# A change to a kernel

A Trainium2 kernel in Tile. Each change is traced through the code before it is run; then its result is given, and at the end why.

## The inputs

From the reference program:

~~~python
D_MODEL = 1024
BATCH = 1
SEQ = 512
DEPTH = 2
MIX_WIDTH = 2 * D_MODEL
RET_WIDTH = MIX_WIDTH // 4
SSD_WIDTH = MIX_WIDTH // 2
FOX_WIDTH = MIX_WIDTH // 4
RET_HEAD_DIM = 128
RET_HEADS = RET_WIDTH // RET_HEAD_DIM
SSD_HEAD_DIM = 64
SSD_HEADS = SSD_WIDTH // SSD_HEAD_DIM
SSD_GROUPS = 2
SSD_STATE = 128
CONV_K = 4
CONV_DIM = SSD_WIDTH + 2 * SSD_GROUPS * SSD_STATE
FOX_HEAD_DIM = 64
FOX_HEADS = FOX_WIDTH // FOX_HEAD_DIM
CHUNK = 128
Q_BLOCK = 128
ROPE_BASE = 10000.0
EPS = 1e-6
IN_SIZES = (RET_WIDTH, RET_WIDTH, RET_WIDTH, RET_WIDTH,
            CONV_DIM, SSD_HEADS, SSD_WIDTH,
            FOX_WIDTH, FOX_WIDTH, FOX_WIDTH, FOX_WIDTH,
            FOX_HEADS)
N_IN = sum(IN_SIZES)
IN_OFFSETS = tuple(int(v) for v in np.cumsum(IN_SIZES)[:-1])
HEAD_DIM = 64
N_A_LAYERS = DEPTH // 2
N_B_LAYERS = DEPTH - N_A_LAYERS
MEM_LEN = 256
MEM_HEADS = 4
MEM_W = MEM_HEADS * HEAD_DIM
RWKV_HEADS = (D_MODEL - MEM_W) // HEAD_DIM
RWKV_W = RWKV_HEADS * HEAD_DIM
def setup_inputs(seed=0):
    out = dict(first_inputs(seed))
    for name, value in second_inputs(seed + 1).items():
        if name != "x":
            out[name + "_2"] = value
    return out
def setup_inputs(seed=0):
    import zlib
    import numpy as np
    out = dict(_drawn_inputs(seed))
    spreads = {}
    factors = {'norm_g': 4.22,
     'conv_b': 5.12,
     'ssd_norm_g': 6.94,
     'b_forget': 2.754,
     'ffn_pre_norm_2': 4.432,
     'mix_norm_2': 3.249,
     'ffn_post_norm_2': 5.507,
     'mem_norm_2': 8.0,
     'mem_q_norm_2': 8.0,
     'mem_k_norm_2': 8.0,
     'a_w_up_2': 4.86,
     'a_a0_2': 3.374,
     'a_kk_scale_2': 56.28,
     'a_k_a_2': 5.947,
     'a_lnx_g_2': 36.013,
     'a_lnx_b_2': 64.0,
     'b_q_norm_2': 8.0,
     'kv_norm_2': 8.0,
     'kv_k_norm_2': 8.0,
     'rel_bias_2': 13.362}
    for name, (base, spread) in spreads.items():
        noise = np.random.default_rng([zlib.crc32(name.encode()), seed]).standard_normal(out[name].shape)
        drawn = base * np.exp(spread * noise) if base else spread * noise
        out[name] = __import__('jax').numpy.asarray(drawn.astype(out[name].dtype))
    for name, factor in factors.items():
        out[name] = (out[name] * factor).astype(out[name].dtype)
    return out
~~~

## The kernel

This version passes the check below. Parts that the changes do not touch are left out, as marked.

~~~python
import math
from contextlib import ExitStack, contextmanager
from itertools import chain, islice
import numpy as np
import concourse.bass as bass
import concourse.tile as tile
from concourse import mybir
F32 = mybir.dt.float32
F32R = mybir.dt.float32r
BF16 = mybir.dt.bfloat16
I32 = mybir.dt.int32
AF = mybir.ActivationFunctionType
ALU = mybir.AluOpType
AX = mybir.AxisListType
P = 128
T = 512
NT = T // P
D = 1024
KD = D // P
FF = 2816
KF = FF // P
NEG = -1e30
RW = 768
NRT = RW // P
HD = 64
NW = (4, 2, 2)
NBA, NBB = 11, 9
IV = 1.0
DP = 2.2
DP2 = 1.0
EO = 3
def _t5_bucket(dist):
    max_exact = 16
    d_f = np.maximum(dist, 1).astype(np.float32)
    large = max_exact + (
        np.log(d_f / np.float32(max_exact)) / np.float32(math.log(2048 / max_exact)) * np.float32(16)
    ).astype(np.int32)
    large = np.minimum(large, 31)
    return np.where(dist < max_exact, dist, large)
_CST = [("ident", P), ("caus", P), ("negm", P), ("rwm", P), ("sel", P), ("bd", P), ("freq", 1)]
CST_OFF = {}
# ... lines 42 to 45 left out
CST_W = _o
UW = 896
# ... lines 48 to 60 left out
    half = 64
# ... lines 62 to 81 left out
_VEC = []
# ... lines 83 to 88 left out
VEC_OFF = {}
# ... lines 90 to 93 left out
VEC_W = _o
def _cols(v):
    return np.asarray(v).reshape(-1, P).T
def _mt(w):
    k, m = w.shape
    return np.ascontiguousarray(w.reshape(k // P, P, m // P, P).transpose(2, 1, 0, 3))
def _tm(w):
    k, n = w.shape
    return np.ascontiguousarray(w.reshape(k // P, P, n).transpose(1, 0, 2))
# ... lines 103 to 178 left out
class Prog:
    def __init__(self, tc, a, out, ctx, upto=99):
        self.tc, self.nc, self.a, self.out, self.upto = tc, tc.nc, a, out, upto
        self.sb = ctx.enter_context(tc.tile_pool(name="sb", bufs=1))
        self.dp = ctx.enter_context(tc.tile_pool(name="dp", bufs=1, space=bass.MemoryType.DRAM))
        self.n = 0
        self.ph = self.pph = None
        self.nt, self.np, self.cur = {}, {}, "G"
    @contextmanager
    def phase(self, name, t, p):
        old = self.ph, self.pph, self.nt, self.np, self.cur
        with self.tc.tile_pool(name=name, bufs=1) as self.ph, \
                self.tc.tile_pool(name=name + "_p", bufs=1, space=bass.MemoryType.PSUM) as self.pph:
            self.nt, self.np, self.cur = t, p, "G"
            yield
        self.ph, self.pph, self.nt, self.np, self.cur = old
    def weave(self, *streams):
        live = [[n, g, 0.0, c * v] for n, g, c, v in streams]
        while live:
            z = min(live, key=lambda x: x[2] / x[3])
            self.cur = z[0]
            try:
                next(z[1])
                z[2] += 1
            except StopIteration:
                live.remove(z)
        self.cur = "G"
    def name(self, s):
        self.n += 1
        return f"{s}_{self.n}"
    def own(self, s, shape=None, bufs=1, tag=None, dt=F32):
        return self.ph.tile(shape or [P, T], dt, name=self.name(s), tag=tag or s, bufs=bufs)
    def xsp(self, s="xs", dt=F32, shape=None):
        return self.sb.tile(shape or [P, T], dt, name=self.name(s), tag="xs", bufs=16)
    def xr(self, s="X", dt=F32, shape=None):
        return self.sb.tile(shape or [P, T], dt, name=self.name(s), tag="xr", bufs=KD)
    def tmp(self, s="t", dt=F32, shape=None):
        c = self.cur
        if isinstance(self.nt[c], str):
            c = self.nt[c]
        return self.own(s, shape, self.nt[c], "t" + c, dt)
    def small(self, s, shape, bufs=2, dt=F32):
        return self.sb.tile(shape, dt, name=self.name(s), tag=s, bufs=bufs)
    def keep(self, s, shape, dt=F32):
        return self.sb.tile(shape, dt, name=s, tag=s, bufs=1)
    def ps(self):
        self.np["n"] = n = self.np.get("n", 0) + 1
        return self.pw(self.np.get("dense", ("ps",))[n % len(self.np.get("dense", ("ps",)))])
    def pw(self, tag=None):
        tag = tag or "p" + self.cur
        if isinstance(self.np[tag], str):
            tag = self.np[tag]
        return self.pph.tile([P, T], F32, name=self.name(tag), tag=tag, bufs=self.np[tag])
    def tt(self, o, x, y, op):
        self.nc.vector.tensor_tensor(o, x, y, op=op)
    def mul(self, o, x, y):
        self.tt(o, x, y, ALU.mult)
    def add(self, o, x, y):
        self.tt(o, x, y, ALU.add)
    def sub(self, o, x, y):
        self.tt(o, x, y, ALU.subtract)
    def ts(self, o, x, s1, op0, s2=None, op1=None):
        if op1 is None:
            self.nc.vector.tensor_scalar(o, x, s1, None, op0=op0)
        else:
            self.nc.vector.tensor_scalar(o, x, s1, s2, op0=op0, op1=op1)
    def stt(self, o, x, s, y, op0, op1):
        self.nc.vector.scalar_tensor_tensor(o, x, s, y, op0=op0, op1=op1)
    def act(self, o, x, f, bias=None, scale=None, accum=None):
        kw = {}
        if bias is not None:
            kw["bias"] = bias
        if scale is not None:
            kw["scale"] = scale
        if accum is not None:
            kw["accum_out"] = accum
        self.nc.scalar.activation(o, x, f, **kw)
    def copy(self, o, x):
        self.nc.scalar.copy(o, x)
    def vcopy(self, o, x):
        self.nc.vector.tensor_copy(o, x)
    def mm(self, o, l, r, start=True, stop=True):
        self.nc.tensor.matmul(o, l, r, start=start, stop=stop)
    def tr(self, o, x):
        n = x.shape[0]
        self.nc.tensor.transpose(o, x, self.ident[0:n, 0:n])
    def mm3(self, o, wh, wl, xh, xl, start, stop):
        self.mm(o, wh, xh, start, False)
        self.mm(o, wh, xl, False, False)
        self.mm(o, wl, xh, False, stop)
    def vec(self, n, i=0, w=1):
        o = VEC_OFF[n][0] + i
        return self.vecs[:, o:o + w]
    def cst(self, n):
        o, w = CST_OFF[n]
        return self.csts[:, o:o + w]
    def wsplit(self, src):
        n, m = src.shape[1], src.shape[2]
        raw = self.sb.tile([P, n, m], F32, name=self.name("raw"), tag="raw", bufs=NW[0])
        self.nc.sync.dma_start(raw, src)
        hi = self.sb.tile([P, n, m], F32R, name=self.name("whi"), tag="whi", bufs=NW[1])
        self.copy(hi, raw)
        lo = self.sb.tile([P, n, m], F32R, name=self.name("wlo"), tag="wlo", bufs=NW[2])
        self.sub(lo, raw, hi.bitcast(F32))
        return hi, lo
    def split(self, hi, lo, x, g=None):
        if g is None:
            self.copy(hi, x)
            self.sub(lo, x, hi.bitcast(F32))
        else:
            self.act(hi, x, AF.Copy, scale=g)
            self.stt(lo, x, g, hi.bitcast(F32), ALU.mult, ALU.subtract)
    def newx(self):
        return [(self.xsp("xh", F32R), self.xsp("xl", F32R)) for _ in range(KD)]
    def fm(self, w, xs, ps=None, start=True, stop=True):
        if ps is None:
            ps = self.ps()
        nk = w.shape[1]
        for c in range(0, nk, 8):
            n = min(8, nk - c)
            wh, wl = self.wsplit(w[:, c:c + n])
            for k in range(n):
                h, l = xs[c + k]
                self.mm3(ps[:, 0:h.shape[-1]], wh[:, k], wl[:, k], h, l, start and c + k == 0, stop and c + k == nk - 1)
        return ps
    def tok(self, x, out, strided=False):
        nt = x.shape[-1] // P
        pt = self.pw()
        for c in range(nt):
            self.tr(pt[:, c * P:(c + 1) * P], x[:, c::nt] if strided else x[:, c * P:(c + 1) * P])
        self.copy(out, pt[:, 0:nt * P].rearrange("p (c x) -> p c x", c=nt))
    def rsqrt(self, x, shape):
        y = self.small("rsy", shape, 3)
        t = self.small("rst", shape, 2)
        yi, xi = y.bitcast(I32), x.bitcast(I32)
        self.ts(yi, xi, 1, ALU.logical_shift_right)
        self.ts(yi, yi, -1, ALU.mult, 0x5F3759DF, ALU.add)
        for _ in range(3):
            self.mul(t, y, y)
            self.stt(t, t, -0.5, x, ALU.mult, ALU.mult)
            self.stt(y, t, 1.5, y, ALU.add, ALU.mult)
        return y
    def sumsq(self, acc, x, first, g=None):
        if first:
            self.act(acc, x, AF.Square, scale=g)
        else:
            n = x.shape[-1]
            sq = self.tmp("sq")
            self.act(sq[:, 0:n], x, AF.Square, scale=g)
            self.add(acc, acc, sq[:, 0:n])
    def stat(self, k, final=False):
        if k == 0:
            self.acc = self.small("acc", [P, T], 1)
        self.sumsq(self.acc, self.X[k], k == 0)
        if final:
            if k == 0:
                self.accf = self.xsp("accf")
            self.sumsq(self.accf, self.X[k], k == 0, self.vec("final", k))
    def norm_rb(self):
        self.rb = self.bcast(self.rstd_tok(self.acc, self.col_d, 1e-6))
# ... lines 339 to 341 left out
        ps = self.pw()
# ... lines 343 to 351 left out
    def rstd_tok(self, acc, col, eps):
        nt = acc.shape[-1] // P
        ps = self.pw()
        for c in range(nt):
            self.mm(ps[:, c:c + 1], acc[:, c * P:(c + 1) * P], col)
        ms = self.small("ms", [P, NT], 2)
        self.ts(ms[:, 0:nt], ps[:, 0:nt], eps, ALU.add)
        return self.rsqrt(ms[:, 0:nt], [P, nt])
    def bcast_ps(self, tok):
        nt = tok.shape[-1]
        ps = self.pw()
        for c in range(nt):
            self.tr(ps[:, c * P:(c + 1) * P], tok[:, c:c + 1].to_broadcast([P, P]))
        return ps[:, 0:nt * P]
    def bcast(self, tok, out=None):
        ps = self.bcast_ps(tok)
        if out is None:
            out = self.small("rb", [P, T], 1)
        o = out[:, 0:ps.shape[-1]]
        self.copy(o, ps)
        return o
    def head_rstd(self, sqs, eps, nt, floor=None):
        n = len(sqs)
        ps = self.pw()
        for i, s in enumerate(sqs):
            for c in range(nt):
                o = (c * n + i) * 2
                self.mm(ps[:, o:o + 2], s[:, c * P:(c + 1) * P], self.bd2)
        w = nt * n * 2
        ms = self.small("hms", [P, 64], 2)
        self.ts(ms[:, 0:w], ps[:, 0:w], eps, ALU.add)
        y = self.rsqrt(ms[:, 0:w], [P, w])
        return y.rearrange("p (c i h) -> p c i h", c=nt, i=n)
    def head_bcast(self, y, tag=None):
        nt = y.shape[1]
        ps = self.pw(tag)
        yb = self.tmp("yb", shape=[P, nt, 2, HD])
        self.copy(yb, y.unsqueeze(3).to_broadcast([P, nt, 2, HD]))
        for c in range(nt):
            self.tr(ps[:, c * P:(c + 1) * P], yb[:, c].rearrange("p h x -> p (h x)"))
        return ps
    def setup(self):
# ... lines 394 to 415 left out
        self.xd = self.dp.tile([KD, P, T], F32, name="xd", tag="xd")
    def memkv(self, l, blk):
        nc, a = self.nc, self.a
        mem = [self.tmp("mem", shape=[P, 2, 256]) for _ in range(4)]
        for i in range(4):
            nc.sync.dma_start(mem[i], a["mem"][:, 2 * i:2 * i + 2])
        mt = [mem[k // 2][:, k % 2] for k in range(KD)]
        acc = self.own("macc", [P, 256])
        for k in range(KD):
            self.sumsq(acc, mt[k], k == 0)
        rb = self.bcast(self.rstd_tok(acc, self.col_d, 1e-6), self.own("memrb", [P, 256]))
        xs = []
        for k in range(KD):
            t = blk("memh", F32R, [P, 2, 256])
            self.split(t[:, 0], t[:, 1], mt[k], self.vec(f"memg{l}", k))
            xs.append((t[:, 0], t[:, 1]))
        yield
        gk = self.small("gk", [P, 1])
        self.stt(gk, self.vec(f"mk{l}"), 0.125, self.vec(f"mq{l}"), ALU.mult, ALU.mult)
        self.mk = kt = (self.kvp if l else self.mp).tile([P, 2, 256], F32, name=f"mkT{l}", tag="mkT")
        self.mv = v = (self.kvp if l else self.mp).tile([P, 2, 256], F32, name=f"mv{l}", tag="mv")
        sqs = []
        for m in range(2):
            ps = self.fm(a[f"mwkv{l}"][m], xs)
            self.mul(kt[:, m], ps[:, 0:256], rb)
            sq = self.tmp("sq", shape=[P, 256])
            self.act(sq, kt[:, m], AF.Square)
            sqs.append(sq)
            yield
        y = self.head_rstd(sqs, 1e-6, 2)
        for m in range(2):
            ps = self.fm(a[f"mwkv{l}"][2 + m], xs)
            vt = self.tmp("vt", shape=[P, 256])
            self.mul(vt, ps[:, 0:256], rb)
            self.tok(vt, v[:, :, m * P:(m + 1) * P])
            pb = self.head_bcast(y[:, :, m])
            self.stt(kt[:, m], kt[:, m], gk, pb[:, 0:256], ALU.mult, ALU.mult)
            yield
# ... lines 454 to 479 left out
    def silu2(self, out, ps):
        th = self.tmp("th")
        self.act(th, ps, AF.Tanh, scale=0.5)
        self.stt(out, th, 1.0, ps, ALU.add, ALU.mult)
    def modulation(self, l):
# ... lines 485 to 494 left out
        for part in (1, 0, 2):
            acc = self.own("macc", [P, 1024])
            for k in range(KD):
                w = self.sb.tile([P, 1024], F32, name=self.name("wad"), tag="raw", bufs=NW[0])
# ... lines 499 to 510 left out
    def mixer(self, l, xold, last):
        nc, a = self.nc, self.a
        X = self.X
# ... lines 514 to 528 left out
        xs = self.newx()
# ... lines 530 to 534 left out
        W = a[f"win{l}"]
# ... lines 536 to 539 left out
        def attn():
            for i in range(4):
                yield from self.fox(l, i, W, xs)
            for h in range(4):
                yield from self.retention(l, h, W, xs)
# ... lines 545 to 548 left out
        WO = a[f"wout{l}"]
# ... lines 550 to 552 left out
        new = []
# ... lines 554 to 575 left out
    def ssd(self, l, W, xs):
        nc, a = self.nc, self.a
        bA = lambda s, shape=None: self.own(s, shape, NBA, "bA")
        ps = self.fm(W[0], xs)
# ... lines 580 to 608 left out
        self.drow = drow = self.dp.tile([24, T], F32, name=f"drow{l}", tag=f"drow{l}")
# ... lines 610 to 629 left out
        def conv(m, i, o):
            ps = self.fm(W[m], xs)
            u = self.own("u", [P, T + 4], 2, "pad")
            nc.gpsimd.memset(u[:, 0:3], 0.0)
            self.copy(u[:, 3:T + 3], ps)
            y, th = self.tmp("cv"), self.tmp("th")
            self.act(y, ps, AF.Identity, scale=cw[:, 36 + i:37 + i], bias=cw[:, 48 + i:49 + i])
            for k in (2, 1, 0):
                self.stt(y, u[:, k:k + T], cw[:, 12 * k + i:12 * k + i + 1], y, ALU.mult, ALU.add)
            self.act(th, y, AF.Tanh)
            self.stt(o, th, 1.0, y, ALU.add, ALU.mult)
            return o
        acc2 = self.own("acc2")
        for g in range(2):
# ... lines 644 to 668 left out
            S = [None]
# ... lines 670 to 686 left out
            for i in range(4):
# ... lines 688 to 691 left out
                for hh in range(2):
# ... lines 693 to 697 left out
                    M = self.tmp("M", shape=[P, NT, P])
# ... lines 699 to 784 left out
    def rot(self, ps, o):
        t = self.tmp("rt")
        self.copy(t[0:HD], ps[HD:P])
        self.copy(t[HD:P], ps[0:HD])
        self.mul(o, ps, self.cos)
        self.mul(t, t, self.sin)
        self.add(o, o, t)
# ... lines 792 to 801 left out
        rv = bB("rv", [P, NT, P])
# ... lines 803 to 831 left out
    def norm_gain(self, g):
        xs = self.newx()
        for k in range(KD):
            self.split(*xs[k], self.X[k], g(k))
        return xs
    def norm_whole(self, g):
        self.norm_rb()
        xs = self.newx()
        for k in range(KD):
            t = self.tmp("h")
            self.stt(t, self.X[k], self.vec(g, k), self.rb, ALU.mult, ALU.mult)
            self.split(*xs[k], t)
        return xs
    def ffn(self, l, nm, first=False, spill=False, final=False, stat=True, hook=None):
        X, a = self.X, self.a
        if first:
            fg = self.small("fg", [P, 8])
            self.mul(fg, self.vec("final", 0, 8), self.vec(f"{nm}{l}", 0, 8))
            xs = self.norm_gain(lambda k: fg[:, k:k + 1])
            self.norm_rb2()
        else:
            xs = self.norm_gain(lambda k: self.vec(f"{nm}{l}", k))
            if stat:
                self.norm_rb()
        rb = self.rb
        W1, W2 = a[f"{nm}1_{l}"], a[f"{nm}2_{l}"]
        for half in range(2):
            hs = []
            for m in range(half * KF // 2, (half + 1) * KF // 2):
                p0 = self.fm(W1[m], xs)
                p1 = self.fm(W1[KF + m], xs)
                gt, th, up = self.tmp("gt"), self.tmp("th"), self.tmp("up")
                self.mul(gt, p0, rb)
                self.act(th, gt, AF.Tanh, scale=0.5)
                self.mul(up, p1, rb)
                self.stt(gt, th, 1.0, gt, ALU.add, ALU.mult)
                self.mul(up, up, gt)
                hh, hl = (self.own("hs", bufs=26, tag="hs", dt=F32R) for _ in range(2))
                self.split(hh, hl, up)
                hs.append((hh, hl))
            if first and half == 0:
                r1 = self.bcast(self.r1t, self.own("r1"))
                for k in range(KD):
                    self.stt(X[k], X[k], self.vec("final", k), r1, ALU.mult, ALU.mult)
            for m in range(KD):
                if half and hook and m == 2:
                    next(hook)
                ps = self.fm(W2[m][:, half * KF // 2:(half + 1) * KF // 2], hs)
                self.stt(X[m], ps, 0.25, X[m], ALU.mult, ALU.add)
                if half and not final:
                    self.stat(m)
                if half and spill:
                    self.nc.sync.dma_start(self.xd[m], X[m])
                if half and final:
                    self.nc.sync.dma_start(self.out[:, m], X[m])
    def memattn(self, qt, alloc, out):
        nc = self.nc
        sqs = []
        for q in qt:
            s = self.tmp("sq")
            self.act(s, q, AF.Square)
            sqs.append(s)
        rq = self.own("mrq", [P, NT, 2, 2])
        self.vcopy(rq, self.head_rstd(sqs, 1e-6, NT))
        yield
        for i in range(2):
            rl = self.own("mrl", [P, NT, 2], 2)
            PT = [None, None]
            for hh in range(2):
# ... lines 901 to 904 left out
                for q2 in range(2):
# ... lines 906 to 911 left out
                    for c in range(2):
                        qb = 2 * q2 + c
                        self.stt(st[:, qb, 1:2], st[:, qb, 0:1], -1.0, rq[:, qb, i, hh:hh + 1], ALU.mult, ALU.mult)
                        self.act(p[:, c], pS[:, c * 256:(c + 1) * 256], AF.Exp, bias=st[:, qb, 1:2], scale=rq[:, qb, i, hh:hh + 1],
                                 accum=st[:, qb, 2:3])
                    Ps.append(p)
                    yield
                nc.vector.reciprocal(rl[:, :, hh:hh + 1], st[:, :, 2:3])
                for kb in range(2):
                    pT = self.pw()
                    for qb in range(NT):
                        self.tr(pT[:, qb * P:(qb + 1) * P], Ps[qb // 2][:, qb % 2, kb * P:(kb + 1) * P])
                    (self.copy if kb else self.vcopy)(PT[hh][kb], pT)
                yield
            po = self.pw("o" + self.cur)
# ... lines 927 to 931 left out
            t = self.tmp("mo")
            self.copy(t, po)
            self.mul(t, t, self.head_bcast(rl))
            self.split(mh, ml, t)
            out.append((mh, ml))
            yield
    def shifted(self, m, o):
        ps = self.fm(self.a["awin"][m], self.xs)
        self.act(o, ps, AF.Copy, scale=self.mu1[:, m:m + 1])
        self.stt(o[:, 1:T], ps[:, 0:T - 1], self.vec("mu", m), o[:, 1:T], ALU.mult, ALU.add)
        return o
    def loras(self):
        self.mu1 = self.mp.tile([P, 20], F32, name="mu1", tag="mu1")
        self.ts(self.mu1, self.vec("mu", 0, 20), -1.0, ALU.mult, 1.0, ALU.add)
        self.lo = lo = self.shifted(0, self.xr("lo"))
        self.act(lo[0:HD], lo[0:HD], AF.Tanh)
        self.gl = gl = self.shifted(1, self.mp.tile([P, T], F32, name="gl", tag="gl"))
        self.act(gl, gl, AF.Tanh, scale=0.5)
        self.ts(gl, gl, 0.5, ALU.mult, 0.5, ALU.add)
    def rwkv(self):
        nc, a, X = self.nc, self.a, self.X
        self.np["dense"] = ("ps", "py")
        xs = self.xs
        self.cur = "A"
        W = a["awin"]
        NCH = T // HD
        CE = -0.5 * math.exp(-0.5)
        NU = 12 * NCH
        cv = lambda t: t.rearrange("p (c x) -> p c x", c=NCH)
        hs = [slice(0, HD), slice(HD, P)]
        scan = self.xr("scan")
        nc.sync.dma_start(scan, a["scan"])
        hka, ka1, hw0, ha0 = (self.own(s, [P, 6]) for s in ("hka", "ka1", "hw0", "ha0"))
# ... lines 965 to 971 left out
        self.stt(cen, self.cst("bd"), -1.0 / HD, self.ident, ALU.mult, ALU.add)
        lo, gl, shifted = self.lo, self.gl, self.shifted
        BK, KR, ECs, VT, qm = [], [], [], [], []
        ascr = self.dp.tile([12, NCH, HD, HD], F32, name="ascr", tag="ascr")
        def keys(i0, i1):
            for i in range(i0, i1):
                k = shifted(2 + i, self.tmp("k"))
                wup = self.own("wup", [P, P], 2)
                nc.sync.dma_start(wup, a["wup"][:, i * P:(i + 1) * P])
                pw = self.pw()
                self.mm(pw, wup[0:HD], lo[0:HD])
                lw = self.tmp("lw")
                self.act(lw, pw, AF.Tanh, bias=hw0[:, i:i + 1], scale=0.5)
                self.act(lw, lw, AF.Identity, bias=colce, scale=CE)
                pa = self.pw()
                self.mm(pa, wup[HD:P], lo[HD:P])
                th = self.tmp("aa")
                self.act(th, pa, AF.Tanh, bias=ha0[:, i:i + 1], scale=0.5)
                sq = self.tmp("sq")
                self.act(sq, k, AF.Square, scale=self.vec("kks", i))
                ps = self.pw()
                for c in range(NT):
                    self.mm(ps[:, 2 * c:2 * c + 2], sq[:, c * P:(c + 1) * P], self.bd2)
                ms = self.small("hms", [P, 64], 2)
                self.ts(ms[:, 0:8], ps[:, 0:8], float(HD), ALU.mult, 1e-36, ALU.max)
                y = self.rsqrt(ms[:, 0:8], [P, 8])
                self.ts(y, y, 1e12, ALU.min)
                G = self.tmp("G")
                nc.vector.tensor_tensor_scan(G, scan, lw, 0.0, op0=ALU.mult, op1=ALU.add)
                pb = self.head_bcast(y.rearrange("p (c h) -> p c h", h=2))
                kk = lw
                self.stt(kk, k, self.vec("kks", i), pb, ALU.mult, ALU.mult)
                self.act(sq, th, AF.Identity, bias=ka1[:, i:i + 1], scale=hka[:, i:i + 1])
                self.mul(k, k, sq)
                self.stt(th, th, 1.0, kk, ALU.add, ALU.mult)
                bk = self.own("bk", [P, NCH, 2, HD], 7)
                kr = self.own("kr", [P, NCH, 2, HD], NRT)
                ec = self.own("ec", [P, NCH], NRT)
                self.act(ec, cv(G)[:, :, HD - 1], AF.Exp)
                ECs.append(ec)
                self.act(kr[:, :, 1], cv(G), AF.Exp)
                self.act(G, G, AF.Exp, scale=-1.0)
                self.stt(bk[:, :, 0], cv(th), 0.5, cv(G), ALU.mult, ALU.mult)
                self.copy(kr[:, :, 0, 0:1], cv(kk)[:, :, 0:1])
                self.mul(kr[:, :, 0, 1:HD], cv(kk)[:, :, 1:HD], kr[:, :, 1, 0:HD - 1])
                self.mul(bk[:, :, 1], cv(k), cv(G))
                BK.append(bk)
                KR.append(kr)
                for hh in range(2):
                    pA = self.pw()
                    for c in range(NCH):
                        self.mm(pA[0:HD, c * HD:(c + 1) * HD], bk[hs[hh], c, 0], kr[hs[hh], c, 0])
                    At = self.tmp("At", shape=[P, NCH, HD])
                    self.mul(At[0:HD], cv(pA[0:HD]), self.cst("rwm")[0:HD, 0:HD].unsqueeze(1).to_broadcast([HD, NCH, HD]))
                    nc.sync.dma_start(ascr[2 * i + hh].rearrange("c s t -> s c t"), At[0:HD])
                yield
        def memq():
            for i in range(2):
                q = self.xr("qm")
                self.copy(q, self.fm(W[20 + i], xs))
                qm.append(q)
                yield
        def rv():
            for i in range(NRT):
                r_ = shifted(8 + i, self.tmp("r"))
                self.mul(KR[i][:, :, 1], KR[i][:, :, 1], cv(r_))
                yield
                VT.append(shifted(14 + i, self.xr("v")))
                yield
        tscr = self.dp.tile([2, 2, NU, 32, 32], F32, name="tscr", tag="tscr")
        def inverse(z):
            af = ascr[6 * z:6 * z + 6].rearrange("h c s t -> (h c) s t")
            Ai, Ti = (self.own(s, [P, 32, 32], 6, "t4") for s in ("Ai", "Ti"))
            for b in range(2):
                nc.sync.dma_start(Ai[48 * b:48 * b + 48], af[:, 32 * b:32 * b + 32, 32 * b:32 * b + 32])
            nc.gpsimd.memset(Ti[0:NU], 0.0)
            nc.gpsimd.memset(Ti[0:NU].rearrange("p s t -> p (s t)")[:, 0:1024:33], 1.0)
            for s in range(31):
                n, w = 31 - s, s + 1
                tm = self.own("tm", [P, 256])
                tv = tm[0:NU, 0:n * w].rearrange("p (t c) -> p t c", t=n)
                self.mul(tv, Ai[0:NU, s, s + 1:32].unsqueeze(2).to_broadcast([NU, n, w]),
                         Ti[0:NU, s, 0:w].unsqueeze(1).to_broadcast([NU, n, w]))
                self.sub(Ti[0:NU, s + 1:32, 0:w], Ti[0:NU, s + 1:32, 0:w], tv)
                if s % 4 == 3:
                    yield
            self.vcopy(Ai[0:NU], Ti[0:NU].rearrange("p s t -> p t s"))
            nc.sync.dma_start(tscr[z, 0], Ti[0:NU])
            nc.sync.dma_start(tscr[z, 1], Ai[0:NU])
            yield
        ts_ = tscr.rearrange("z k (b h c) s t -> z k b h c s t", b=2, c=NCH)
        rvg = rv()
        st = [dict() for _ in range(NRT)]
        def prep(i):
            d, vt = st[i], VT[i]
            d["SV"] = SV = self.own("SV", [P, NCH, P], 6, "t4")
            pv = self.pw()
            for c in range(NT):
# ... lines 1070 to 1074 left out
            rr = self.tmp("rr")
            self.stt(cv(rr), KR[i][:, :, 1], self.vec("rk", i), BK[i][:, :, 1], ALU.mult, ALU.mult)
            pbo = self.pw()
            self.mm(pbo, self.cst("bd"), rr)
# ... lines 1079 to 1082 left out
            for c4 in range(2):
                pb = self.pw()
                for c in range(4):
                    self.tr(pb[:, c * P:(c + 1) * P], BK[i][:, 4 * c4 + c].rearrange("p a b -> p (a b)"))
                (self.copy if c4 else self.vcopy)(bkt[:, 4 * c4:4 * c4 + 4], pb.rearrange("p (c x) -> p c x", c=4))
            yield
            big = self.own("PR", [P, 2, NCH, HD], 6, "t4")
            d["PR"] = PR = [big[:, hh] for hh in range(2)]
            PA = [self.tmp("PA", shape=[P, NCH, HD]) for _ in range(2)]
# ... lines 1092 to 1128 left out
        def chain(i):
            d = st[i]
            SV, TT, BV, PR, bkt = d["SV"], d["TT"], d["BV"], d["PR"], d["bkt"]
            d["py"] = py = self.pw("py")
            S = None
            for c in range(NCH):
                rhs = BV[:, c * HD:(c + 1) * HD]
                if S is not None:
                    p1 = self.pw()
                    for r in hs:
                        self.mm(p1[r, 0:HD], KR[i][r, c, 0], S[r])
                    self.add(rhs, rhs, p1[:, 0:HD])
                p2 = self.pw()
                for r in hs:
                    self.mm(p2[r, 0:HD], TT[r, c], rhs[r])
                self.act(SV[0:HD, c, 0:HD], p2[0:HD, 0:HD], AF.Copy, scale=-1.0)
                self.ts(SV[0:HD, c, HD:P], p2[HD:P, 0:HD], -1.0, ALU.mult)
                Sn = None
                if c < NCH - 1:
                    p3 = self.pw()
                    for r in hs:
                        self.mm(p3[r, 0:HD], bkt[:, c, r], SV[:, c, r])
                    e = ECs[i][:, c:c + 1]
                    Sn = self.own("Sn", [P, HD], 8)
                    if S is None:
                        self.ts(Sn, p3[:, 0:HD], e, ALU.mult)
                    else:
                        Se = self.own("Se", [P, HD], 4)
                        self.act(Se, S, AF.Copy, scale=e)
                        self.stt(Sn, p3[:, 0:HD], e, Se, ALU.mult, ALU.add)
                for hh, r in enumerate(hs):
                    o = py[r, c * HD:(c + 1) * HD]
                    if S is not None:
                        self.mm(o, S[r], KR[i][r, c, 1], True, False)
                    self.mm(o, SV[:, c, r], PR[hh][:, c], S is None, True)
                S = Sn
                yield
        def fin(i):
            py, vt = st[i]["py"], VT[i]
            y, sq = self.tmp("y"), self.tmp("sq")
            self.copy(y, py)
            self.act(sq, y, AF.Square)
            rt = self.head_rstd([sq], 64e-5, NT)
            pg = self.pw()
            gup = self.own("gup", [P, P], 2, "wup")
            nc.sync.dma_start(gup, a["gup"][:, i * P:(i + 1) * P])
            self.mm(pg, gup, gl)
            gg = self.tmp("gg")
            self.copy(gg, pg)
            pb = self.head_bcast(rt[:, :, 0])
            self.mul(y, y, pb)
            self.stt(y, y, self.vec("lng", i), vt, ALU.mult, ALU.add)
            self.mul(y, y, gg)
            m = self.own("kr", [P, 2, T], NRT, "kr", F32R)
            self.split(m[:, 0], m[:, 1], y)
            mix[i if i < 4 else i + 2] = (m[:, 0], m[:, 1])
        def memout():
            i = 4
            for z in self.memattn(qm, lambda s, dt: self.own(s, [P, T], 7, "bk", dt), mmix):
                while mmix and i < 6:
                    mix[i] = mmix.pop(0)
                    i += 1
                yield
            while mmix:
                mix[i] = mmix.pop(0)
                i += 1
        def wout(m, k0, k1, new):
            ps = self.fm(a["awout"][m][:, k0:k1], mix[k0:k1])
            if new:
                xo = self.tmp("xo")
                nc.sync.dma_start(xo, self.xd[m])
                self.X[m] = self.xr()
                self.add(self.X[m], xo, ps)
            else:
                self.add(self.X[m], self.X[m], ps)
        def early():
            for m in range(6):
                wout(m, 0, 6, True)
                yield
        self.X = [None] * KD
        mix, mmix = [None] * KD, []
        preps = [prep(i) for i in range(NRT)]
        mem, out = memout(), early()
        def first():
            for i in range(2):
                next(rvg)
                yield
            for i in range(2):
                next(preps[0])
                next(rvg)
                yield
            yield from memq()
        for _ in keys(0, 3):
            pass
        self.weave(("A", inverse(0), 8, IV), ("A", first(), 6, 1.0))
        self.np["dense"] = ("ps",)
        self.cur = "B"
        for _ in preps[0]:
            pass
        k2, i2 = keys(3, 6), inverse(1)
        for i in range(NRT):
            cg = chain(i)
            for s in range(NCH):
                self.cur = "A"
                next(cg)
                self.cur = "B"
                if s < 5 and i + 1 < NRT:
                    next(preps[i + 1], None)
                if s == 1 and i:
                    fin(i - 1)
                if s in (3, 6):
                    next(rvg, None)
                if i == 0 and s in (1, 4, 7):
                    next(k2)
                if i == 1:
                    next(i2)
                if 1 < i < 5:
                    if s in (1, 2, 4, 5, 7):
                        next(mem, None)
                    if i == 4 and s == 3:
                        for _ in mem:
                            pass
                if i > 4 or i == 4 and s > 3:
                    if s % 2:
                        next(out, None)
        fin(NRT - 1)
        for _ in out:
            pass
        self.cur = "G"
        for m in range(KD):
            if m < 6:
                wout(m, 6, 8, False)
            else:
                wout(m, 0, 8, True)
            self.stat(m)
    def sharedkv(self, mk):
        a = self.a
        xs = self.norm_gain(lambda k: self.vec("kvg", k))
        self.norm_rb()
        rb = self.rb
        gk = self.small("gk", [P, 1])
        self.stt(gk, self.vec("kvk"), 0.125, self.vec("bq"), ALU.mult, ALU.mult)
        self.dk, self.dv = [], []
        def keys(m):
            k = self.kvp.tile([P, T], F32, name=f"dk{m}", tag=f"dk{m}", bufs=1)
            self.mul(k, self.fm(a["kvkw"][m], xs), rb)
            sq = self.tmp("sq")
            self.act(sq, k, AF.Square)
            self.dk.append(k)
            return self.head_rstd([sq], 1e-6, NT)
        def values(m):
            vt = self.tmp("vt")
            self.mul(vt, self.fm(a["kvvw"][m], xs), rb)
            v = self.kvp.tile([P, NT, P], F32, name=f"dv{m}", tag=f"dv{m}", bufs=1)
            self.tok(vt, v, m > 1)
            self.dv.append(v)
        for m in range(6):
            y = keys(m)
            next(mk, None)
            values(m)
            pb = self.head_bcast(y[:, :, 0])
            self.stt(self.dk[m], self.dk[m], gk, pb, ALU.mult, ALU.mult)
    def biasrows(self):
# ... lines 1292 to 1295 left out
        self.bscr = self.dp.tile([4, UW], F32, name="bscr", tag="bscr")
# ... lines 1297 to 1303 left out
    def biastile(self, h, rev):
        ht, bt = self.tmp("ht"), self.own("bias", [P, T], 4)
        row = self.bscr[h]
        for o, w, c in ((0, 256, 0), (384, P, 256), (640, P, 384)):
            self.nc.sync.dma_start(ht[:, c:c + w], bass.AP(row.tensor, row.offset + o, [[1, P], [1, w]]))
        ps = self.pw()
        self.mm(ps, rev, ht)
        self.copy(bt, ps)
        return bt
    def dilpair(self, i, q, out, sel):
# ... lines 1314 to 1326 left out
        L = []
        for hh in range(2):
            r = slice(hh * HD, hh * HD + HD)
            LA, LB = self.own("LA", [P, NT, 256], 4), self.own("LB", [P, NT, 256], 4)
# ... lines 1331 to 1381 left out
        for part, blks in ((0, blkA), (1, blkB)):
            for z in (blks[0:4], blks[4:]):
                PT = []
# ... lines 1385 to 1414 left out
    def dilq(self, ms):
        for m in ms:
            self.dq[m] = t = self.xr("dq")
            self.mul(t, self.fm(self.a["bwq"][m], self.xs), self.rb)
            yield
    def dilated(self):
        nc, a = self.nc, self.a
        q, mix, mmix = self.dq, {}, []
        sel = self.own("dsel", [P, T + 4 + P])
        nc.sync.dma_start(sel, a["dsel"])
        def wout(m, ks):
            k0 = ks[0]
            ps = self.fm(a["bwout"][m][:, k0:k0 + len(ks)], [([mix[0]] + mmix + [mix.get(1)])[k] for k in ks])
            if k0 == 0:
                xo = self.tmp("xo")
                nc.sync.dma_start(xo, self.xd[m])
                self.X[m] = self.xr()
                self.add(self.X[m], xo, ps)
            else:
                self.add(self.X[m], self.X[m], ps)
        def second():
            yield from self.dilq((1, 3, 5))
            yield from self.dilpair(1, q, mix, sel)
        def rest():
            yield from self.dilq((6, 7))
            yield from self.memattn([q[6], q[7]], lambda s, dt: self.xsp(s, dt), mmix)
            while 0 not in mix:
                yield
            for m in range(EO):
                wout(m, [0, 1, 2])
                yield
        self.X = [None] * KD
        self.weave(("A", self.dilpair(0, q, mix, sel), 12, DP), ("C", second(), 15, 1.0), ("B", rest(), 15 + EO, DP2))
        for m in range(KD):
            wout(m, [3] if m < EO else [0, 1, 2, 3])
            self.stat(m)
    def run(self):
# ... lines 1452 to 1455 left out
        for k in range(KD):
            x = self.xr()
            nc.sync.dma_start(x, a["x"][:, k])
            self.X.append(x)
        pf = dict(t={"G": 6}, p={"ps": 4, "pG": 2})
        with self.phase("mixer", {"A": 5, "B": 5, "G": 2}, {"ps": 3, "pA": 2, "pB": 2, "oB": 1, "pG": "pB"}):
            for l in range(2):
                if u > 3 + l:
                    self.mixer(l, [a["x"][:, m] for m in range(KD)] if l == 0 else self.xd, l == 1)
        mem = lambda s, dt, shape: self.own(s, shape, KD, "memh", dt)
        if u > 5:
            with self.tc.tile_pool(name="mkv0", bufs=1) as self.mp:
                with self.phase("ffn0", **pf):
                    mk = self.memkv(0, mem)
                    self.ffn(0, "pre", True, spill=True, hook=mk)
                    self.xs = self.norm_whole("mix0")
                    if u > 6:
                        self.loras()
                    for _ in mk:
                        pass
                if u > 6:
                    with self.phase("rwkv", {"A": 10, "B": "A", "G": "A"},
                                    {"ps":2,"pA":2,"pB":3,"oB":"pB","py":1,"pG":"pB"}):
                        self.rwkv()
        if u > 7:
            with self.tc.tile_pool(name="kv", bufs=1) as self.kvp:
                with self.phase("ffn1", **pf):
                    self.ffn(0, "post")
                    if u > 8:
                        self.sharedkv(self.memkv(1, mem))
                    if u > 9:
                        self.biasrows()
                        self.ffn(1, "pre", spill=True, stat=False)
                    if u > 10:
                        self.xs = self.norm_gain(lambda k: self.vec("mix1", k))
                        self.norm_rb()
                        self.dq = {}
                        for _ in self.dilq((0, 2, 4)):
                            pass
                if u > 10:
                    with self.phase("dil", {"A": 6, "B": 9, "C": "A", "G": "B"},
                                    {"ps": 2, "pA": 2, "oA": 2, "pB": 2, "oB": "pB", "pC": "pA", "oC": "oA", "pG": "pB"}):
                        self.dilated()
# ... lines 1499 to 1504 left out
def _c2(c1):
    v = np.float32(2 * math.pi - c1)
    i = int(np.array(v).view(np.int32)) & ~0xFFF
    return float(np.array(i, np.int32).view(np.float32))
def body(tc, a, out, upto=99):
    with ExitStack() as ctx:
        Prog(tc, a, out, ctx, upto).run()
def kernel(**inputs):
# ... lines 1513 to 1516 left out
    for name, arr in prep(inputs).items():
        arr = np.ascontiguousarray(arr)
        arrays[f"in_{name}"] = arr
        aps[name] = nc.dram_tensor(f"in_{name}", arr.shape, mybir.dt.from_np(arr.dtype), kind="ExternalInput").ap()
    out = nc.dram_tensor("out_0", (P, KD, T), F32, kind="ExternalOutput").ap()
# ... lines 1522 to 1527 left out
~~~

## The check

Each version is built for the chip and then run in the instruction-level simulator with its race detector on. The run must end, and the outputs must be finite and agree with the reference within bounds. A version can fail by a data race, a semaphore race, a deadlock, NaN or inf, wrong values, a read of memory that it has not written, or a refusal by the build. The simulator fills memory that was never written with NaN and refuses most reads of bytes that still belong to an earlier tile. Tile gives a tile its slot at its first write; tiles of one tag take their slots in the order in which the code first writes them, while other ready work may be reordered; a deadlock over slots is found when the kernel is built.

## Change 1, to the kernel above

~~~diff
--- before.py
+++ after.py
@@ -29,6 +29,10 @@
 DP = 2.2
 DP2 = 1.0
 EO = 3
+QF = (4, 2, 2, 2, 2, 3)
+NE = 6
+MK = 3
+HK = 1
 def _t5_bucket(dist):
     max_exact = 16
     d_f = np.maximum(dist, 1).astype(np.float32)
@@ -258,7 +262,7 @@
     def vcopy(self, o, x):
         self.nc.vector.tensor_copy(o, x)
     def mm(self, o, l, r, start=True, stop=True):
-        self.nc.tensor.matmul(o, l, r, start=start, stop=stop)
+        self.last = self.nc.tensor.matmul(o, l, r, start=start, stop=stop)
     def tr(self, o, x):
         n = x.shape[0]
         self.nc.tensor.transpose(o, x, self.ident[0:n, 0:n])
@@ -290,9 +294,7 @@
             self.stt(lo, x, g, hi.bitcast(F32), ALU.mult, ALU.subtract)
     def newx(self):
         return [(self.xsp("xh", F32R), self.xsp("xl", F32R)) for _ in range(KD)]
-    def fm(self, w, xs, ps=None, start=True, stop=True):
-        if ps is None:
-            ps = self.ps()
+    def fms(self, w, xs, ps, start=True, stop=True):
         nk = w.shape[1]
         for c in range(0, nk, 8):
             n = min(8, nk - c)
@@ -300,6 +302,12 @@
             for k in range(n):
                 h, l = xs[c + k]
                 self.mm3(ps[:, 0:h.shape[-1]], wh[:, k], wl[:, k], h, l, start and c + k == 0, stop and c + k == nk - 1)
+                yield
+    def fm(self, w, xs, ps=None, start=True, stop=True):
+        if ps is None:
+            ps = self.ps()
+        for _ in self.fms(w, xs, ps, start, stop):
+            pass
         return ps
     def tok(self, x, out, strided=False):
         nt = x.shape[-1] // P
@@ -874,7 +882,7 @@
                 for k in range(KD):
                     self.stt(X[k], X[k], self.vec("final", k), r1, ALU.mult, ALU.mult)
             for m in range(KD):
-                if half and hook and m == 2:
+                if half and hook and m == HK:
                     next(hook)
                 ps = self.fm(W2[m][:, half * KF // 2:(half + 1) * KF // 2], hs)
                 self.stt(X[m], ps, 0.25, X[m], ALU.mult, ALU.add)
@@ -935,10 +943,14 @@
             self.split(mh, ml, t)
             out.append((mh, ml))
             yield
-    def shifted(self, m, o):
-        ps = self.fm(self.a["awin"][m], self.xs)
+    def shifts(self, m, o):
+        ps = self.ps()
+        yield from self.fms(self.a["awin"][m], self.xs, ps)
         self.act(o, ps, AF.Copy, scale=self.mu1[:, m:m + 1])
         self.stt(o[:, 1:T], ps[:, 0:T - 1], self.vec("mu", m), o[:, 1:T], ALU.mult, ALU.add)
+    def shifted(self, m, o):
+        for _ in self.shifts(m, o):
+            pass
         return o
     def loras(self):
         self.mu1 = self.mp.tile([P, 20], F32, name="mu1", tag="mu1")
@@ -975,7 +987,8 @@
         ascr = self.dp.tile([12, NCH, HD, HD], F32, name="ascr", tag="ascr")
         def keys(i0, i1):
             for i in range(i0, i1):
-                k = shifted(2 + i, self.tmp("k"))
+                k = self.tmp("k")
+                yield from self.shifts(2 + i, k)
                 wup = self.own("wup", [P, P], 2)
                 nc.sync.dma_start(wup, a["wup"][:, i * P:(i + 1) * P])
                 pw = self.pw()
@@ -1024,20 +1037,22 @@
                     At = self.tmp("At", shape=[P, NCH, HD])
                     self.mul(At[0:HD], cv(pA[0:HD]), self.cst("rwm")[0:HD, 0:HD].unsqueeze(1).to_broadcast([HD, NCH, HD]))
                     nc.sync.dma_start(ascr[2 * i + hh].rearrange("c s t -> s c t"), At[0:HD])
-                yield
         def memq():
             for i in range(2):
                 q = self.xr("qm")
                 self.copy(q, self.fm(W[20 + i], xs))
                 qm.append(q)
                 yield
-        def rv():
-            for i in range(NRT):
-                r_ = shifted(8 + i, self.tmp("r"))
-                self.mul(KR[i][:, :, 1], KR[i][:, :, 1], cv(r_))
-                yield
-                VT.append(shifted(14 + i, self.xr("v")))
-                yield
+        def rvs(z):
+            for y, i in z:
+                if y == "r":
+                    r_ = self.tmp("r")
+                    yield from self.shifts(8 + i, r_)
+                    self.mul(KR[i][:, :, 1], KR[i][:, :, 1], cv(r_))
+                else:
+                    v = self.xr("v")
+                    yield from self.shifts(14 + i, v)
+                    VT.append(v)
         tscr = self.dp.tile([2, 2, NU, 32, 32], F32, name="tscr", tag="tscr")
         def inverse(z):
             af = ascr[6 * z:6 * z + 6].rearrange("h c s t -> (h c) s t")
@@ -1060,7 +1075,6 @@
             nc.sync.dma_start(tscr[z, 1], Ai[0:NU])
             yield
         ts_ = tscr.rearrange("z k (b h c) s t -> z k b h c s t", b=2, c=NCH)
-        rvg = rv()
         st = [dict() for _ in range(NRT)]
         def prep(i):
             d, vt = st[i], VT[i]
@@ -1141,6 +1155,7 @@
                 p2 = self.pw()
                 for r in hs:
                     self.mm(p2[r, 0:HD], TT[r, c], rhs[r])
+                d["last"] = self.last
                 self.act(SV[0:HD, c, 0:HD], p2[0:HD, 0:HD], AF.Copy, scale=-1.0)
                 self.ts(SV[0:HD, c, HD:P], p2[HD:P, 0:HD], -1.0, ALU.mult)
                 Sn = None
@@ -1192,8 +1207,9 @@
             while mmix:
                 mix[i] = mmix.pop(0)
                 i += 1
-        def wout(m, k0, k1, new):
-            ps = self.fm(a["awout"][m][:, k0:k1], mix[k0:k1])
+        def wouts(m, k0, k1, new):
+            ps = self.ps()
+            yield from self.fms(a["awout"][m][:, k0:k1], mix[k0:k1], ps)
             if new:
                 xo = self.tmp("xo")
                 nc.sync.dma_start(xo, self.xd[m])
@@ -1201,33 +1217,37 @@
                 self.add(self.X[m], xo, ps)
             else:
                 self.add(self.X[m], self.X[m], ps)
-        def early():
-            for m in range(6):
-                wout(m, 0, 6, True)
+        def dense():
+            yield from rvs([("v", 2)])
+            yield from keys(3, 6)
+            yield from rvs([(y, i) for i in (3, 4, 5) for y in "rv"])
+            while mix[5] is None:
                 yield
+            for m in range(NE):
+                yield from wouts(m, 0, 6, True)
         self.X = [None] * KD
         mix, mmix = [None] * KD, []
         preps = [prep(i) for i in range(NRT)]
-        mem, out = memout(), early()
+        mem, fill = memout(), dense()
         def first():
-            for i in range(2):
-                next(rvg)
-                yield
-            for i in range(2):
+            yield from rvs([("r", 0), ("v", 0)])
+            for y in "rv":
                 next(preps[0])
-                next(rvg)
-                yield
+                yield from rvs([(y, 1)])
             yield from memq()
+            yield from rvs([("r", 2)])
         for _ in keys(0, 3):
             pass
-        self.weave(("A", inverse(0), 8, IV), ("A", first(), 6, 1.0))
+        self.weave(("A", inverse(0), 8, IV), ("A", first(), 42, 1.0))
         self.np["dense"] = ("ps",)
         self.cur = "B"
         for _ in preps[0]:
             pass
-        k2, i2 = keys(3, 6), inverse(1)
+        i2 = inverse(1)
         for i in range(NRT):
             cg = chain(i)
+            while i + 1 < NRT and len(VT) < i + 2 or i and len(BK) < NRT:
+                next(fill)
             for s in range(NCH):
                 self.cur = "A"
                 next(cg)
@@ -1236,10 +1256,6 @@
                     next(preps[i + 1], None)
                 if s == 1 and i:
                     fin(i - 1)
-                if s in (3, 6):
-                    next(rvg, None)
-                if i == 0 and s in (1, 4, 7):
-                    next(k2)
                 if i == 1:
                     next(i2)
                 if 1 < i < 5:
@@ -1248,18 +1264,16 @@
                     if i == 4 and s == 3:
                         for _ in mem:
                             pass
-                if i > 4 or i == 4 and s > 3:
-                    if s % 2:
-                        next(out, None)
+                with self.tc.issue_after(st[i]["last"].ins):
+                    for _ in range(QF[i]):
+                        next(fill, None)
         fin(NRT - 1)
-        for _ in out:
+        for _ in fill:
             pass
         self.cur = "G"
         for m in range(KD):
-            if m < 6:
-                wout(m, 6, 8, False)
-            else:
-                wout(m, 0, 8, True)
+            for _ in wouts(m, 6 if m < NE else 0, 8, m >= NE):
+                pass
             self.stat(m)
     def sharedkv(self, mk):
         a = self.a
@@ -1469,6 +1483,8 @@
                     mk = self.memkv(0, mem)
                     self.ffn(0, "pre", True, spill=True, hook=mk)
                     self.xs = self.norm_whole("mix0")
+                    for _ in range(MK):
+                        next(mk)
                     if u > 6:
                         self.loras()
                     for _ in mk:
~~~

### Trace

1. Hunks in order.
 - Constants `QF`, `NE`, `MK`, `HK` are added.
 - `mm` stores the matmul's return in `self.last`.
 - `fm` is split into generator `fms`, which yields after each `mm3`, and a draining `fm` (tags raw, whi, wlo, ps).
 - The ffn hook moves from m == 2 to m == 1.
 - `shifted` becomes `shifts` plus a drain.
 - `keys` yields inside `shifts` and loses its trailing yield.
 - `rv` becomes `rvs(z)` (tags tA, xr).
 - `chain` records `d["last"]` after p2.
 - `wout` becomes `wouts`, and `early` becomes `dense`, which carries v2, keys 3..5, r/v 3..5 and six output blocks.
 - `first` also does r2, and its weave weight becomes 42.
 - The main loop gets a `while` before each pair, and the `QF` fill calls sit inside `issue_after`.
 - The tail uses `wouts`.
 - `run` advances `mk` three times before `loras`.

2. Hook and `MK`. `memkv(0)` yields once after the memh splits, then for k0, k1, v0 and v1, which is five yields. The hook uses one and `for _ in range(MK)` uses three, so `next(mk)` cannot run out, and `for _ in mk` finishes the rest. Is `y` (rsy, 3 slots) overwritten across `loras`? `loras` calls no `rsqrt`. The two `sqs` tiles are consumed by `head_rstd` in the third of those calls, before `loras`. At m = 1 of the second half, the first `memkv` part holds four `mem` tiles plus a rotating sq in 6 tG slots, as it would at m = 2, since no ffn temporary is alive between blocks. `self.xs` is set by `norm_whole` before `loras` reads it. Closed.

3. `fms` suspended with an open accumulation. The ps tile, wh and wl stay live across yields. Does another stream take tag ps, raw, whi or wlo meanwhile? In the weave, `inverse(0)` uses none of them, and `memq` runs inside `first` after the previous `fms` ended. In the main loop only `fill` uses `ps()`; chain uses pA and py, and the printed prep, fin and memattn use `pw`, which gives pB. `self.np["dense"] = ("ps",)` is set before `fill` starts, so py is not taken by it. The Trainium skill states that `first_mm` clears bits over its own bank and quadrants. The interleaved chain matmuls and transposes are in other tiles, hence other banks, so the half-built sums keep their bits. Closed.

4. First-write order. `k = self.tmp("k")`, `r_` and `v` are created before the yields, but their first write is `self.act(o, ps, ...)` after the last matmul. They therefore hold no slot while suspended, and prep or fin tiles written meanwhile simply come first. After `shifts`, the keys body has no yield, so its k, lw, aa, sq, G, yb and At tiles do not straddle other work.

5. Weave counts. `first` yields 8+8 (r0, v0), 8+8 (r1, v1), 2 (memq) and 8 (r2), which is 42 and matches the weight. `next(preps[0])` first runs after `VT.append(v)` for v0 and after the KR[0] multiply. r2 multiplies KR[2], which `keys(0, 3)` made. Closed.

6. Fill by hand, i = 0. The `while` asks len(VT) < 2; VT holds two, so it does not run. QF[0] = 4 over 8 steps gives 32 nexts: v2 takes yields 1-8 and keys 3..5 take 9-32. The keys 3 body runs at next 17 (s = 4) and keys 4 at next 25 (s = 6). Before i = 1, `i and len(BK) < NRT` holds with BK = 5, so next 33 runs the keys 5 body. Could the loop leave between `BK.append(bk)` and the ascr DMA? No yield lies between them; the generator stops only inside r3's `fms`. So `ascr[6:12]` is written before `inverse(1)` is traced. Those bodies ran at s = 1, 4, 7 before; the new points are after the fifth `preps[1]` step or later, so prep's live temporaries are no more demanding as far as the printed lines show (prep is partly left out).

7. i = 1 to 3. Sixteen nexts each. i = 1 goes from 33 to 49: r3 is multiplied at next 41 and v3 appended at 49. i = 2 reaches 65 with v4 appended, and i = 3 reaches 81 with v5 appended. The `while` needs VT of 3, 4, 5 and 6 at i = 1, 2, 3 and 4, and each is met. KR[3] gets r3 in i = 1 while `prep(3)` starts in i = 2; KR[5] gets r5 at next 73 (i = 3) while `prep(5)` starts in i = 4. `inverse(1)` has 7 + 1 yields and i = 1 gives 8 nexts, so tscr[1] is stored before `prep(3)`.

8. i = 4 and 5. `while mix[5] is None: yield` guards the output blocks. They also read mix[0..3]. Could mix[5] be set before `fin(3)` writes mix[3]? mem gets 10 nexts by the end of i = 3, and memattn's printed yields number 1 + 2·7 = 15, with the second output on the last. So mix[5] comes with the drain at i = 4, s = 3, and `fin(3)` ran at s = 1. mix[0:6] is complete. Blocks take 6 yields; 10 nexts in i = 4 and 24 in i = 5 make 34 of 36, and `for _ in fill` finishes. The tail adds mix[6:8] for m < 6 and takes 0:8 for 6 and 7. Each X[m] is written once and updated once.

9. Tag xr, 8 slots. First-write order is lo, scan, v0, v1, qm0, qm1, v2, v3; then v4 can take the slot of lo or scan, whose last readers are in keys 5, traced earlier. X[0..5] need v0..v3, qm0, qm1 or scan/lo reuse, and `fin(0..3)` and mem are traced before. X[6], X[7] follow `fin(5)`. The kr tag: `fin(0)` takes the seventh tile after all six KR are written, and KR[0]'s readers are done by then. No circular wait.

10. `issue_after`. Could the added edges close a cycle? They run from a fill PE instruction to p2 of chain(i), c = s, traced earlier. The one backward wait is py (1 slot): chain(i)'s py matmul waits for `self.copy(y, py)` in `fin(i-1)`, traced at s = 1. p2 of c = 0 and c = 1 needs rhs, TT and the Sn state, not py. Hence fill work and its tA tiles ahead of fin's `y` can be scheduled, and the copy follows. `d["last"]` is assigned in the first `next(cg)`, before its read. The edge adds order only; semaphores remain Tile's. Closed.

11. Weighing. No tile shape or buffer count changed, the matmul order inside every sum is the same, and all engine operands are as before. The riskiest access is `mix[0:6]` in `wouts` started by the mix[5] test, closed by `fin(i - 1)` at s == 1 ahead of the mem drain at s == 3. Remaining doubt is scheduling in omitted prep lines with the new edges. The forecast is a pass.

Verdict before the run: it passes the check (chance of passing: 84 in 100).

### Result

The version passed the check.

## Why change 1 passed

A near version produced NaN or inf:

~~~text
NonfiniteError: ascr_11216 has 16384 nan elements, 33.33333333333333%
~~~

From that version to this one:

~~~diff
--- before.py
+++ after.py
@@ -1247,5 +1247,5 @@
         for i in range(NRT):
             cg = chain(i)
-            while i + 1 < NRT and len(VT) < i + 2:
+            while i + 1 < NRT and len(VT) < i + 2 or i and len(BK) < NRT:
                 next(fill)
             for s in range(NCH):
~~~

The weakest place is `inverse(1)`, which loads `ascr[6:12]` at the first `next(i2)`, in pair 1 at s = 0. The removed `next(k2)` calls at s of 1, 4 and 7 had run all three bodies of `keys(3, 6)` in pair 0.

Now `QF[0]` = 4 gives 32 advances in pair 0: 8 for v2 and 24 for the matmuls of keys 3 to 5. The generator stops on the last yield of keys 5, with its body and its two `ascr` stores still to come.

The near version tests only `len(VT) < i + 2`. At i = 1 VT already holds 3, so nothing more runs, and `next(i2)` precedes `next(fill, None)` in the step. One load of `inverse` covers 48 × 32 × 32 = 49152 elements; two unwritten heads of 8 chunks are 16 × 1024 = 16384, the message's 33.33%.

`or i and len(BK) < NRT` forces advance 33. It runs the keys 5 body through both stores and stops inside r3, so the writes are traced before the read. The rule comes from the code and the message: a load traced before the store that fills it reads unwritten bytes.

On a chip. No chip run of this version is shown, and a pass in the simulator leaves that open.

The trace in hindsight. The forecast was right. Step 6 decided it: the 32 advances, `len(BK) < NRT` holding with BK at 5, and the body running through both stores at advance 33 all recount. The near version's message confirms that line as the guard. Step 11 nevertheless ranked the `mix[5]` test as riskiest, although step 6 held the access that had really failed.

Step 8 is false in "Each X[m] is written once and updated once": that holds for m = 0 to 5, while 6 and 7 are written once over 0:8 and never updated.

Step 6 rested partly on left-out prep lines for temporaries. The pass settles that doubt and the scheduling doubts about the new edges in step 10.

To carry over. When generator work is sliced finer and paced by a quota, count the advances up to each later reader, and where the count does not reach the stores of a buffer it reads, require a completion test that does; here the test on one product (`len(VT) < i + 2`) did not cover another (`ascr`).
